# A change to a kernel

A Trainium2 kernel in Tile for eight cores. Each change is traced through the code before it is run; then its result is given, and at the end why.

## The inputs

From the reference program:

~~~python
D_MODEL = 1024
BATCH = 1
SEQ = 512
DEPTH = 1
CTX_LEN = 256
GRID_W = 64
CHUNK = 64
EPS = 1e-6
RET_HEADS = 4
RET_DK = 256
RET_DV = 512
RET_QK = RET_HEADS * RET_DK
RET_V = RET_HEADS * RET_DV
ROPE_THETA = 10000.0
ROPE_FREQS = RET_DK // 4
SSD_INNER = 2 * D_MODEL
SSD_HEADDIM = 64
SSD_HEADS = SSD_INNER // SSD_HEADDIM
SSD_GROUPS = 8
SSD_HPG = SSD_HEADS // SSD_GROUPS
SSD_STATE = 128
SSD_BC = SSD_GROUPS * SSD_STATE
SSD_CONV_W = 5
SSD_CONV_DIM = SSD_INNER + 2 * SSD_BC
SSD_NORM_GROUP = SSD_INNER // SSD_GROUPS
N_BRANCH = 2
IN_SIZES = (RET_QK, RET_QK, RET_V, RET_V, SSD_INNER, SSD_CONV_DIM, 2 * SSD_HEADS, N_BRANCH * D_MODEL)
IN_OFFSETS = tuple(int(o) for o in np.cumsum(IN_SIZES)[:-1])
IN_DIM = int(sum(IN_SIZES))
kernel_name = 'hybrid_retention_ssd_dit_layer'
_first_inputs = setup_float32
~~~

The reference program's inputs, by name, type and shape, before any split over the cores:

~~~text
x: bfloat16 [1, 512, 1024]
c: bfloat16 [1, 1024]
ctx: bfloat16 [1, 256, 1024]
c_ctx: bfloat16 [1024]
w_mod: bfloat16 [1, 1024, 3072]
b_mod: bfloat16 [1, 3072]
norm_pre_w: bfloat16 [1, 1024]
norm_post_w: bfloat16 [1, 1024]
w_in: bfloat16 [1, 1024, 14400]
ret_decay: bfloat16 [1, 2, 4]
ret_gn_w: bfloat16 [1, 2048]
ssd_conv_w: bfloat16 [1, 5, 4096]
ssd_conv_b: bfloat16 [1, 4096]
ssd_dt_bias: bfloat16 [1, 2, 32]
ssd_a_log: bfloat16 [1, 2, 32]
ssd_D: bfloat16 [1, 32]
ssd_norm_w: bfloat16 [1, 2048]
w_ret_o: bfloat16 [1, 2048, 1024]
w_ssd_o: bfloat16 [1, 2048, 1024]
w_out: bfloat16 [1, 1024, 1024]
~~~

## The kernel

This version passes the check below.

~~~python
import numpy as np
import ml_dtypes
import concourse.bass as bass
import concourse.tile as tile
from concourse import mybir
from concourse.libnrt import (
    PhysicalAddress,
    get_dma_mask_from_physical,
    logical_to_physical_core_id,
)
from concourse.kernels.custom_comms.mesh import (
    tile_mesh_allgather_device,
    tile_mesh_alltoall_device,
)
A8 = ("core_a", "core_b", "hbm")
GROUPS = [list(range(8))]
BF = mybir.dt.bfloat16
F32 = mybir.dt.float32
AF = mybir.ActivationFunctionType
ALU = mybir.AluOpType
EPS = 1e-6
def input_shard_spec():
    return {
        "w_mod": (None, None, A8),
        "b_mod": (None, A8),
        "ret_decay": (None, None, ("core_a", "core_b")),
        "ret_gn_w": (None, A8),
        "ssd_dt_bias": (None, None, A8),
        "ssd_a_log": (None, None, A8),
        "ssd_D": (None, A8),
        "ssd_norm_w": (None, A8),
    }
def rope_tables():
    t = np.arange(512)
    inv = 10000.0 ** (-np.arange(64, dtype=np.float64) / 64)
    ang = np.concatenate(
        [np.outer(inv, t // 64), np.outer(inv, t % 64)], axis=0
    )
    return np.concatenate([np.cos(ang), np.sin(ang)], axis=1).astype(ml_dtypes.bfloat16)
def kernel(tc, ins, outs):
    nc = tc.nc
    V, S, G, T, SP = nc.vector, nc.scalar, nc.gpsimd, nc.tensor, nc.sync
    out = outs[0]
    rope_dram = nc.inline_tensor(rope_tables(), name="rope_table")
    pid = nc.partition_id()
    head = pid // 2
    par = pid % 2
    with tc.sbuf_pool(name="sb", bufs=1) as sb, tc.psum_pool(
        name="ps", bufs=1
    ) as pp:
        def sbt(shape, dt, name, bufs=1, tag=None):
            return sb.tile(shape, dt, name=name, tag=tag or name, bufs=bufs)
        def pst(name, dt=F32, cols=512):
            return pp.tile([128, cols], dt, name=name, tag="pj", bufs=5)
        def psx(name, dt=F32, cols=512):
            return pp.tile([128, cols], dt, name=name, tag="px", bufs=3)
        loads = {}
        def gate(load, *after):
            for a in after:
                tc.add_manual_dep(load.ins, a.ins.name, mybir.DependencyInfo(mybir.DependencyClass.Sync, mybir.DependencyReason.DATA), reason="load order")
            return load
        E = mybir.EngineType
        order = tc.manual_schedule(engines={E.PE, E.Activation, E.DVE, E.SP})
        order.__enter__()
        rowsa = sbt([16, 128], BF, "rowsa")
        rowsb = sbt([11, 128], BF, "rowsb")
        rowsc = sbt([12, 128], BF, "rowsc")
        wmod = sbt([128, 8, 384], BF, "wmod", tag="w2")
        xl = sbt([128, 4, 1024], BF, "xl", tag="w0")
        xc = sbt([128, 2, 1024], BF, "xc", tag="zg")
        cwb = sbt([6, 4096], BF, "cwb", tag="w3")
        bcb = sbt([128, 22], BF, "bcb")
        wx = sbt([128, 8, 512], BF, "wx", tag="w1")
        wv = sbt([128, 8, 264], BF, "wv")
        wdt = sbt([128, 8, 64], BF, "wdt")
        xlv = ins["x"][0].rearrange("(a p) d -> p a d", p=128)
        xcv = ins["ctx"][0].rearrange("(a p) d -> p a d", p=128)
        win = ins["w_in"][0].rearrange("(k p) n -> p k n", p=128)
        SP.dma_start(out=rowsa[0:8, :], in_=ins["c"].rearrange("o (a p) -> (o a) p", p=128))
        S.dma_start(out=rowsa[8:16, :], in_=ins["c_ctx"].rearrange("(a p) -> a p", p=128))
        wm1 = SP.dma_start(out=wmod[:], in_=ins["w_mod"][0].rearrange("(k p) n -> p k n", p=128))
        S.dma_start(out=rowsb[0:3, :], in_=ins["b_mod"].rearrange("o (b p) -> (o b) p", p=128))
        SP.dma_start(out=xl[:, 0, :], in_=xlv[:, 0, :])
        S.dma_start(out=rowsb[3:11, :], in_=ins["norm_pre_w"].rearrange("o (a p) -> (o a) p", p=128))
        SP.dma_start(out=xl[:, 1, :], in_=xlv[:, 1, :])
        S.dma_start(out=xl[:, 2, :], in_=xlv[:, 2, :])
        SP.dma_start(out=xl[:, 3, :], in_=xlv[:, 3, :])
        onesf = sbt([128, 128], F32, "onesf")
        V.memset(onesf[:], 1.0)
        idf = sbt([128, 128], F32, "idf")
        warm = sbt([128, 1], F32, "warm")
        S.activation(warm[:], onesf[:, 0:1], AF.Tanh)
        def sel(o, op, sign):
            G.affine_select(out=o[:], in_=onesf[:], pattern=[[-sign, 128]], compare_op=op, fill=0.0, base=0, channel_multiplier=sign)
        sel(idf, ALU.is_equal, 1)
        onesb = sbt([128, 512], BF, "onesb", tag="kperm0")
        V.memset(onesb[:], 1.0)
        ident = sbt([128, 128], BF, "ident")
        V.tensor_copy(ident[:], idf[:])
        negh = sbt([128, 8], F32, "negh")
        V.memset(negh[:], -0.5)
        epsc = sbt([128, 2], F32, "epsc")
        V.memset(epsc[:, 0:1], EPS)
        V.memset(epsc[:, 1:2], 4 * EPS)
        G.dma_start(out=cwb[0:5, :], in_=ins["ssd_conv_w"][0])
        G.dma_start(out=cwb[5:6, :], in_=ins["ssd_conv_b"][:, :])
        ssq = sbt([128, 2, 6], F32, "ssq")
        sqj = sbt([128, 512], BF, "sqj", tag="ssrc")
        sqj2 = sbt([128, 512], BF, "sqj2", tag="srcv")
        rst = sbt([128, 6], F32, "rst")
        diag = sbt([128, 6, 128], BF, "diag")
        hl = sbt([128, 8, 512], BF, "hl")
        hc = sbt([128, 8, 256], BF, "hc")
        scl = sbt([128, 8, 2], F32, "scl")
        def rows_sq(t):
            src = xl[:, t, :] if t < 4 else xc[:, t - 4, :]
            S.activation(sqj[:], src[:, 0:512], AF.Square, accum_out=ssq[:, 0, t : t + 1])
            V.scalar_tensor_tensor(sqj2[:], src[:, 512:1024], 1.0, src[:, 512:1024], ALU.mult, ALU.mult, accum_out=ssq[:, 1, t : t + 1])
        def rows_pow(a, n):
            V.tensor_tensor(ssq[:, 0, a : a + n], ssq[:, 0, a : a + n], ssq[:, 1, a : a + n], ALU.add)
            S.activation(rst[:, a : a + n], ssq[:, 0, a : a + n], AF.Sqrt, bias=epsc[:, 0:1], scale=1.0 / 1024)
            V.reciprocal(rst[:, a : a + n], rst[:, a : a + n])
        def rows_diag(a, n):
            for t in range(a, a + n):
                V.tensor_scalar(diag[:, t, :], ident[:], rst[:, t : t + 1], None, ALU.mult)
        def htr(d, src, n, o):
            p = psx("phl", F32, 128 * n)
            for t in range(n):
                T.matmul(p[:, 128 * t : 128 * t + 128], src[:, t, 128 * d : 128 * d + 128], diag[:, o + t, :], start=True, stop=True)
            return p
        def hev(d, p, dst, c):
            if d % 2 == 0:
                V.tensor_scalar(dst[:, d, :], p[:], scl[:, d, c : c + 1], modv[:, d, c : c + 1], ALU.mult, ALU.add)
            else:
                S.activation(dst[:, d, :], p[:], AF.Identity, bias=modv[:, d, c : c + 1], scale=scl[:, d, c : c + 1])
        pr1 = psx("pr1", BF, 64)
        T.transpose(pr1[:, 0:16], rowsa[:], ident[0:16, 0:16])
        scb = sbt([128, 2, 8], BF, "scb")
        th = sbt([128, 16], F32, "th")
        S.activation(th[:], pr1[:, 0:16], AF.Tanh, scale=0.5)
        S.activation(warm[:], epsc[:, 0:1], AF.Sqrt)
        V.scalar_tensor_tensor(scb[:].rearrange("p a b -> p (a b)"), th[:], 1.0, pr1[:, 0:16], ALU.add, ALU.mult)
        warmp = pst("warmp")
        def warm_pe(n):
            for i in range(n):
                T.matmul(warmp[:], onesb[:, 0:128], onesb[:], start=True, stop=True)
        warm_pe(5)
        pm = psx("pm", F32, 8)
        for b in range(3):
            for k in range(8):
                T.matmul(pm[:, 2 * b : 2 * b + 2], wmod[:, k, 128 * b : 128 * b + 128], scb[:, :, k], start=(k == 0), stop=(k == 7))
        pr1b = psx("pr1b", BF, 64)
        T.transpose(pr1b[:, 0:11], rowsb[:], ident[0:11, 0:11])
        v1b = sbt([128, 11], F32, "v1b")
        V.tensor_copy(v1b[:], pr1b[:, 0:11])
        mods = sbt([128, 3, 2], F32, "mods")
        warm_pe(11)
        modi = V.scalar_tensor_tensor(mods[:], pm[:, 0:6].rearrange("p (a b) -> p a b", b=2), 0.5, v1b[:, 0:3].unsqueeze(2).to_broadcast([128, 3, 2]), ALU.mult, ALU.add)
        moda = sbt([128, 8, 6], F32, "moda")
        tile_mesh_allgather_device(tc, moda[:], mods[:].rearrange("p a b -> p (a b)"), "R p f -> S p R f", replica_groups=GROUPS, stream="mod")
        modv = moda[:].rearrange("p r (b c) -> p (r b) c", c=2)
        lastsend = [modi]
        modtrig = tc.last_collective.last_trigger
        queue = []
        def load(o, i, depth=2):
            d = SP.dma_start(out=o, in_=i)
            if len(queue) < depth:
                gate(d, lastsend[0])
            else:
                gate(d, queue[-depth])
            queue.append(d)
        for t in range(2):
            gate(SP.dma_start(out=xc[:, t, :], in_=xcv[:, t, :]), wm1)
        load(wx[:, :, 0:256], win[:, :, bass.ds(pid * 256 + 8192, 256)], 4)
        load(wx[:, :, 256:384], win[:, :, bass.ds(pid * 128 + 10240, 128)], 4)
        load(wx[:, :, 384:512], win[:, :, bass.ds(pid * 128 + 11264, 128)], 4)
        SP.dma_start(out=bcb[:, 0:8], in_=ins["ssd_dt_bias"].rearrange("o a b -> (o a b)").partition_broadcast(128))
        SP.dma_start(out=bcb[:, 8:16], in_=ins["ssd_a_log"].rearrange("o a b -> (o a b)").partition_broadcast(128))
        load(wdt[:], win[:, :, 12288:12352], 4)
        load(wv[:, :, 0:256], win[:, :, bass.ds(pid * 256 + 2048, 256)], 4)
        SP.dma_start(out=bcb[:, 16:20], in_=ins["ssd_D"].rearrange("o a -> (o a)").partition_broadcast(128))
        SP.dma_start(out=bcb[:, 20:22], in_=ins["ret_decay"].rearrange("o a b -> (o a b)").partition_broadcast(128))
        wkq = sbt([128, 2, 8, 256], BF, "wkq", tag="w3")
        wk, wq = wkq[:, 0], wkq[:, 1]
        load(wk, win[:, :, bass.ds(head * 256 + 1024, 256)], 4)
        load(wq, win[:, :, bass.ds(head * 256, 256)], 4)
        rope = sbt([128, 2, 256], BF, "rope", tag="rsrc")
        load(rope[:], rope_dram[:, :].rearrange("p (a t) -> p a t", a=2)[:, :, bass.ds(par * 256, 256)], 4)
        wzg = sbt([128, 8, 512], BF, "wzg")
        load(wzg[:, :, 0:256], win[:, :, bass.ds(pid * 256 + 6144, 256)], 4)
        load(wzg[:, :, 256:512], win[:, :, bass.ds(pid * 256 + 4096, 256)], 4)
        SP.dma_start(out=rowsc[0:8, :], in_=ins["norm_post_w"].rearrange("o (a p) -> (o a) p", p=128))
        SP.dma_start(out=rowsc[8:10, :], in_=ins["ret_gn_w"].rearrange("o (a p) -> (o a) p", p=128))
        SP.dma_start(out=rowsc[10:12, :], in_=ins["ssd_norm_w"].rearrange("o (a p) -> (o a) p", p=128))
        wgt = sbt([128, 8, 256], BF, "wgt")
        load(wgt[:, :, 0:128], win[:, :, bass.ds(pid * 128 + 12352, 128)], 4)
        load(wgt[:, :, 128:256], win[:, :, bass.ds(pid * 128 + 13376, 128)], 4)
        wso = sbt([128, 16, 1024], BF, "wso")
        wsov = ins["w_ssd_o"][0].rearrange("(k p) n -> p k n", p=128)
        wrov = ins["w_ret_o"][0].rearrange("(k p) n -> p k n", p=128)
        wov = ins["w_out"][0].rearrange("(k p) n -> p k n", p=128)
        for i in range(8):
            load(wso[:, 2 * i : 2 * i + 2, :], wsov[:, 2 * i : 2 * i + 2, :])
        for t in range(4):
            rows_sq(t)
        rows_pow(0, 4)
        rows_diag(0, 4)
        V.scalar_tensor_tensor(scl[:], modv[:, 8:16, :], 1.0, v1b[:, 3:11].unsqueeze(2).to_broadcast([128, 8, 2]), ALU.add, ALU.mult)
        cwx = sbt([6, 512], BF, "cwx")
        V.tensor_copy(cwx[:, 0:256], cwb[:, bass.ds(pid * 256, 256)])
        V.tensor_copy(cwx[:, 256:384], cwb[:, bass.ds(pid * 128 + 2048, 128)])
        V.tensor_copy(cwx[:, 384:512], cwb[:, bass.ds(pid * 128 + 3072, 128)])
        pxl = [pst(f"pxl{ct}") for ct in range(2)]
        ph = {}
        for d in range(3):
            ph[d] = htr(d, xl, 4, 0)
        for d in range(8):
            hev(d, ph[d], hl, 0)
            for ct in range(2):
                T.matmul(pxl[ct][:], wx[:, d, 128 * ct : 128 * ct + 128], hl[:, d, :], start=(d == 0), stop=(d == 7))
            if d + 3 < 8:
                ph[d + 3] = htr(d + 3, xl, 4, 0)
        mgt = sbt([128, 128], F32, "mgt")
        mlt = sbt([128, 128], F32, "mlt")
        mle = sbt([128, 128], F32, "mle")
        mge = sbt([128, 128], F32, "mge")
        half = sbt([128, 128], F32, "half")
        ui = sbt([128, 896], F32, "ui")
        with tc.issue_after(modtrig.ins):
            sel(mgt, ALU.is_gt, 1)
            sel(mge, ALU.is_ge, 1)
            sel(mlt, ALU.is_gt, -1)
            sel(mle, ALU.is_ge, -1)
            G.memset(half[:], 0.0)
            for a in range(2):
                for b in range(2):
                    G.tensor_copy(half[64 * a : 64 * a + 64, 64 * b : 64 * b + 64], idf[64 * a : 64 * a + 64, 64 * a : 64 * a + 64])
            G.iota(ui[:], pattern=[[1, 896]], base=-384, channel_multiplier=-1, allow_small_or_imprecise_dtypes=True)
        pr2 = psx("pr2", BF, 64)
        for ct in range(4):
            T.transpose(pr2[:, 6 * ct : 6 * ct + 6], cwx[:, 128 * ct : 128 * ct + 128], ident[0:6, 0:6])
        v2 = sbt([128, 4, 6], F32, "v2")
        V.tensor_copy(v2[:].rearrange("p a b -> p (a b)"), pr2[:, 0:24])
        dgw = sbt([128, 20, 128], BF, "dgw", tag="xw")
        for ct in range(4):
            G.tensor_tensor(dgw[:, 5 * ct : 5 * ct + 5, :], ident[:].unsqueeze(1).to_broadcast([128, 5, 128]), v2[:, ct, 0:5].unsqueeze(2).to_broadcast([128, 5, 128]), ALU.mult)
        act = [sbt([128, 768 if ct < 3 else 512], BF, f"act{ct}") for ct in range(4)]
        raws, rawcs = {}, {}
        def xl_mm(ct):
            p = pst("pxl")
            for k in range(8):
                T.matmul(p[:], wx[:, k, 128 * ct : 128 * ct + 128], hl[:, k, :], start=(k == 0), stop=(k == 7))
            return p
        def xl_ev(ct, p):
            raw = sbt([128, 516], BF, f"raw{ct}", 4, tag="raw")
            G.memset(raw[:, 0:2], 0.0)
            G.memset(raw[:, 514:516], 0.0)
            (S.copy if ct % 2 else V.tensor_copy)(raw[:, 2:514], p[:])
            raws[ct] = raw
        def xc_mm(ct):
            p = pst("pxc", F32, 256)
            for k in range(8):
                T.matmul(p[:], wx[:, k, 128 * ct : 128 * ct + 128], hc[:, k, :], start=(k == 0), stop=(k == 7))
            rawc = sbt([128, 260], BF, f"rawc{ct}", 3, tag="rawc")
            G.memset(rawc[:, 0:2], 0.0)
            G.memset(rawc[:, 258:260], 0.0)
            V.tensor_copy(rawc[:, 2:258], p[:])
            rawcs[ct] = rawc
        def conv_dve(ct):
            acc = sbt([128, 512], F32, "cacc", tag="tb")
            V.tensor_scalar(acc[:], raws[ct][:, 0:512], v2[:, ct, 0:1], None, ALU.mult)
            for k in range(1, 5):
                o = acc[:] if k < 4 else act[ct][:, 256:768]
                V.scalar_tensor_tensor(o, raws[ct][:, k : k + 512], v2[:, ct, k : k + 1], acc[:], ALU.mult, ALU.add)
        def conv_dve_silu(ct):
            S.activation(act[ct][:, 256:768], act[ct][:, 256:768], AF.Silu, bias=v2[:, ct, 5:6])
        def conv(ct):
            a, nt = act[ct], (768 if ct < 3 else 512)
            q = pst("pcv")
            for k in range(5):
                T.matmul(q[:], dgw[:, 5 * ct + k, :], raws[ct][:, k : k + 512], start=(k == 0), stop=(k == 4))
            S.activation(a[:, nt - 512 : nt], q[:], AF.Silu, bias=v2[:, ct, 5:6])
        def convc(ct):
            q = pst("pcvc", F32, 256)
            for k in range(5):
                T.matmul(q[:], dgw[:, 5 * ct + k, :], rawcs[ct][:, k : k + 256], start=(k == 0), stop=(k == 4))
            S.activation(act[ct][:, 0:256], q[:], AF.Silu, bias=v2[:, ct, 5:6])
        bcf = sbt([128, 22], F32, "bcf")
        vt = sbt([128, 6, 256], BF, "vt")
        dtr = sbt([128, 6, 8], F32, "dtr")
        def vproj(t):
            p = pst("pv", F32, 264)
            for k in range(8):
                lh = hc[:, k, 128 * t : 128 * t + 128] if t < 2 else hl[:, k, 128 * (t - 2) : 128 * (t - 2) + 128]
                T.matmul(p[:], lh, wv[:, k, :], start=(k == 0), stop=(k == 7))
            S.copy(vt[:, t, :], p[:, 0:256])
            V.tensor_tensor(dtr[:, t, :], p[:, 256:264], bcf[:, 0:8], ALU.add)
        perms = {}
        def perm(w, nm):
            res = []
            for b in range(2):
                o = sbt([128, 8, 128], BF, f"{nm}perm{b}", tag=f"{nm}perm{b}")
                V.tensor_copy(o[:].rearrange("p k (a f) -> p k a f", a=2), w.rearrange("p k (a b f) -> p k b a f", a=2, b=2)[:, :, b])
                res.append(o)
            perms[nm] = res
        rows_sq(4)
        rows_sq(5)
        rows_pow(4, 2)
        rows_diag(4, 2)
        p2 = xl_mm(2)
        xl_ev(0, pxl[0])
        xl_ev(1, pxl[1])
        xl_ev(2, p2)
        V.tensor_copy(bcf[:], bcb[:])
        ph = {}
        for d in range(3):
            ph[d] = htr(d, xc, 2, 4)
        p3 = pst("pxl")
        for d in range(8):
            hev(d, ph[d], hc, 1)
            T.matmul(p3[:], wx[:, d, 384:512], hl[:, d, :], start=(d == 0), stop=(d == 7))
            if d + 3 < 8:
                ph[d + 3] = htr(d + 3, xc, 2, 4)
        V.tensor_copy(wv[:, :, 256:260], wdt[:, :, bass.ds(pid * 4, 4)])
        V.tensor_copy(wv[:, :, 260:264], wdt[:, :, bass.ds(pid * 4 + 32, 4)])
        xl_ev(3, p3)
        perm(wk, "k")
        perm(wq, "q")
        mgtb = sbt([128, 128], BF, "mgtb")
        mltb = sbt([128, 128], BF, "mltb")
        mleb = sbt([128, 128], BF, "mleb")
        mgeb = sbt([128, 128], BF, "mgeb")
        for o, i in ((mgtb, mgt), (mltb, mlt), (mleb, mle), (mgeb, mge)):
            V.tensor_copy(o[:], i[:])
        dgD = sbt([128, 4, 128], BF, "dgD")
        for h in range(4):
            V.tensor_scalar(dgD[:, h, :], ident[:], bcf[:, 16 + h : 17 + h], None, ALU.mult)
        conv_dve(0)
        vproj(2)
        vproj(3)
        conv_dve(1)
        vproj(4)
        vproj(5)
        vproj(0)
        vproj(1)
        mine = sbt([128, 1280], BF, "mine")
        kqx = sbt([128, 2, 1280], BF, "kqx")
        cos, sin = rope[:, 0, :], rope[:, 1, :]
        qkraw = {}
        def qk_mm(nm, b):
            p = pst("pqk", F32, 384)
            for k in range(8):
                T.matmul(p[:, 0:256], perms[nm][b][:, k, :], hl[:, k, bass.ds(par * 256, 256)], start=(k == 0), stop=(k == 7))
            if nm == "k":
                for k in range(8):
                    T.matmul(p[:, 256:384], perms[nm][b][:, k, :], hc[:, k, bass.ds(par * 128, 128)], start=(k == 0), stop=(k == 7))
                S.copy(mine[:, 384 * b : 384 * b + 128], p[:, 256:384])
            r = sbt([128, 256], BF, f"{nm}raw{b}")
            S.copy(r[:], p[:, 0:256])
            qkraw[nm, b] = r
        def qk_rope(nm):
            for b in range(2):
                o = 384 * b + 128 if nm == "k" else 768 + 256 * b
                t1 = sbt([128, 256], BF, "ropet", 2)
                t2 = sbt([128, 256], BF, "ropet", 2)
                V.tensor_tensor(t1[:], qkraw[nm, b][:], cos, ALU.mult)
                V.tensor_tensor(t2[:], qkraw[nm, 1 - b][:], sin, ALU.mult)
                V.tensor_tensor(mine[:, o : o + 256], t1[:], t2[:], ALU.subtract if b == 0 else ALU.add)
        dtf = dtr[:].rearrange("p a b -> p (a b)")
        dt = sbt([128, 6, 8], F32, "dt")
        S.activation(dt[:].rearrange("p a b -> p (a b)"), dtf, AF.Softplus)
        lg = sbt([128, 2], F32, "lg")
        S.activation(lg[:], bcf[:, 20:22], AF.Softplus, scale=-1.0)
        negA = sbt([128, 8], F32, "negA")
        S.activation(negA[:], bcf[:, 8:16], AF.Exp)
        av = sbt([128, 6, 8], F32, "av")
        V.scalar_tensor_tensor(av[:], dt[:], -1.0, negA[:].unsqueeze(1).to_broadcast([128, 6, 8]), ALU.mult, ALU.mult)
        qk_mm("k", 0)
        qk_mm("k", 1)
        qk_rope("k")
        qk_mm("q", 0)
        qk_mm("q", 1)
        xc_mm(0)
        xc_mm(1)
        pcs = psx("pcs", F32, 144)
        T.matmul(pcs[:, 0:24], mgt[:], av[:, :, 0:4], start=True, stop=True)
        T.matmul(pcs[:, 24:48], mlt[:], av[:, :, 4:8], start=True, stop=True)
        T.matmul(pcs[:, 48:72], mle[:], av[:, :, 0:4], start=True, stop=True)
        T.matmul(pcs[:, 72:96], mge[:], av[:, :, 4:8], start=True, stop=True)
        T.matmul(pcs[:, 96:144], onesf[:], av[:].rearrange("p a b -> p (a b)"), start=True, stop=True)
        ee = sbt([128, 144], F32, "ee")
        S.activation(ee[:], pcs[:], AF.Exp)
        wfb = sbt([128, 6, 2, 4], F32, "wfb")
        eev = ee[:, 0:48].rearrange("p (d c h) -> p c d h", d=2, c=6)
        V.tensor_tensor(wfb[:], eev, dt[:].rearrange("p c (d h) -> p c d h", d=2), ALU.mult)
        eiv = ee[:, 48:96].rearrange("p (d c h) -> p c d h", d=2, c=6)
        etot = ee[:, 96:144].rearrange("p (c d h) -> p c d h", c=6, d=2)
        ddt = sbt([128, 6, 4], F32, "ddt")
        V.tensor_tensor(ddt[:], dt[:, :, 0:4], dt[:, :, 4:8], ALU.subtract)
        nlb = sbt([128, 1], F32, "nlb")
        V.tensor_copy(nlb[:], lg[:, 1:2])
        lnq = -float(np.log(16.0))
        bfc = sbt([128, 3], F32, "bfc")
        V.tensor_scalar(lg[:], lg[:], -1.0, None, ALU.mult)
        V.memset(bfc[:, 2:3], lnq)
        V.tensor_scalar(bfc[:, 0:1], lg[:, 0:1], 256.0, lnq, ALU.mult, ALU.add)
        V.tensor_scalar(bfc[:, 1:2], lg[:, 1:2], 512.0, lnq, ALU.mult, ALU.add)
        tu = sbt([128, 896], F32, "tu")
        tb = sbt([128, 896], F32, "tb")
        V.tensor_scalar(tu[:], ui[:], 0.0, lg[:, 0:1], ALU.max, ALU.mult)
        V.tensor_scalar(tb[:], ui[:], 0.0, nlb[:, 0:1], ALU.min, ALU.mult)
        V.tensor_tensor(tu[:], tu[:], tb[:], ALU.add)
        xc_mm(2)
        qk_rope("q")
        dl = sbt([128, 896], BF, "dl")
        S.activation(dl[:], tu[:], AF.Exp, bias=bfc[:, 2:3])
        df = sbt([128, 640], F32, "df", tag="tu")
        db = sbt([128, 640], F32, "db", tag="tb")
        S.activation(df[:], ui[:, 256:896], AF.Exp, bias=bfc[:, 0:1], scale=lg[:, 0:1])
        S.activation(db[:], ui[:, 256:896], AF.Exp, bias=bfc[:, 1:2], scale=nlb[:, 0:1])
        dc = sbt([128, 640], BF, "dc")
        V.tensor_tensor(dc[:], df[:], db[:], ALU.add)
        mms, mmt = {}, {}
        def mmul(c):
            cc = c + 2
            if c % 2 == 0:
                mmt[c // 2] = sbt([128, 2, 4, 128], BF, f"mm{c // 2}", tag=f"qperm{c // 2}")
            mm = mmt[c // 2][:, c % 2]
            for h in range(4):
                V.tensor_scalar(mm[:, h, :], mleb[:], ddt[:, cc, h : h + 1], dt[:, cc, 4 + h : 5 + h], ALU.mult, ALU.add)
            mms[c] = mm
        for c in range(4):
            mmul(c)
        order.__exit__(None, None, None)
        with tc.collective(replica_groups=GROUPS, shared_outs=[kqx[:]], sems=1, stream="kq") as cc:
            (recv,) = cc.sems
            for arm in tc.SwitchCoreId([E.Pool]):
                rank = arm.logical % 8
                pair = [logical_to_physical_core_id(arm.logical - rank % 2 + r, arm.node_id_4, trn_type="TRN2") for r in range(2)]
                got = 0
                for r in (1 - rank % 2, rank % 2):
                    to = PhysicalAddress.from_phys(pair[r])
                    cc.remote_dma(kqx[:, rank % 2, :], mine[:], remote_sem=recv, pid=to.pnc, routing_id=to.rid, dma_engine_mask=get_dma_mask_from_physical(pair[rank % 2], pair[r]))
                    got += bin(get_dma_mask_from_physical(pair[r], pair[rank % 2])).count("1")
                cc.wait_inc(recv, got, acquire=[kqx[:]])
        order = tc.manual_schedule(engines={E.PE, E.Activation, E.DVE, E.SP})
        order.__enter__()
        conv_dve_silu(0)
        conv_dve_silu(1)
        xs0, xs1, bT, cT = act
        conv(2)
        convc(0)
        convc(1)
        convc(2)
        conv(3)
        xst = sbt([128, 6, 256], BF, "xst")
        bt = sbt([128, 6, 128], BF, "bt")
        xw = sbt([128, 6, 2, 256], BF, "xw")
        def tok(c):
            p = psx("ptr", BF, 384)
            T.transpose(p[:, 0:128], xs0[:, 128 * c : 128 * c + 128], ident[:])
            T.transpose(p[:, 128:256], xs1[:, 128 * c : 128 * c + 128], ident[:])
            T.transpose(p[:, 256:384], bT[:, 128 * c : 128 * c + 128], ident[:])
            S.copy(xst[:, c, :], p[:, 0:256])
            V.tensor_copy(bt[:, c, :], p[:, 256:384])
        def weigh(c, eng):
            lo, hi = (0, 1) if c == 2 else ((1, 2) if c == 5 else (0, 2))
            eng.tensor_tensor(
                xw[:, c, lo:hi].rearrange("p d (h e) -> p d h e", h=4),
                xst[:, c, :].rearrange("p (h e) -> p h e", h=4).unsqueeze(1).to_broadcast([128, hi - lo, 4, 64]),
                wfb[:, c, lo:hi].unsqueeze(3).to_broadcast([128, hi - lo, 4, 64]),
                ALU.mult,
            )
        pin = [sbt([128, 2, 4, 128], BF, f"pin{i}", tag=f"kperm{i}") for i in range(2)]
        les = {}
        def seg(c):
            cc = c + 2
            rf = sbt([128, 4, 128], BF, "rf", 4)
            rb = sbt([128, 4, 128], BF, "rb", 4)
            G.tensor_tensor(rf[:], mleb[:].unsqueeze(1).to_broadcast([128, 4, 128]), av[:, cc, 0:4].unsqueeze(2).to_broadcast([128, 4, 128]), ALU.mult)
            G.tensor_tensor(rb[:], mgeb[:].unsqueeze(1).to_broadcast([128, 4, 128]), av[:, cc, 4:8].unsqueeze(2).to_broadcast([128, 4, 128]), ALU.mult)
            p = pst("pseg")
            T.matmul(p[:], mgtb[:], rf[:].rearrange("p h i -> p (h i)"), start=True, stop=False)
            T.matmul(p[:], mltb[:], rb[:].rearrange("p h i -> p (h i)"), start=False, stop=True)
            le = sbt([128, 4, 128], BF, "le", 4)
            S.activation(le[:].rearrange("p h i -> p (h i)"), p[:], AF.Exp)
            les[c] = le
        def segmul(c):
            mm = mms[c]
            V.tensor_tensor(mm, mm, ssc[:, c, :].unsqueeze(1).to_broadcast([128, 4, 128]), ALU.mult)
            V.tensor_tensor(pin[c // 2][:, c % 2], mm, les[c][:], ALU.mult)
        st = sbt([128, 4, 2, 256], BF, "st")
        s0 = sbt([128, 2, 256], BF, "s0")
        def contr(c, d):
            p = psx("pct", F32, 256)
            T.matmul(p[:], bt[:, c, :], xw[:, c, d, :], start=True, stop=True)
            return p
        def bch(c, d):
            return etot[:, c, d].unsqueeze(2).to_broadcast([128, 4, 64])
        def hv(ap):
            return ap.rearrange("p (h e) -> p h e", h=4)
        def state0(d):
            p = contr((0, 1)[d], d)
            V.tensor_copy(s0[:, d, :], p[:])
        def step(i, d):
            tgts = [2, 3, 4, 5] if d == 0 else [5, 4, 3, 2]
            c = ([1 - d] + tgts[:3])[i]
            prev = s0[:, d, :] if i == 0 else st[:, tgts[i - 1] - 2, d, :]
            p = contr(c, d)
            tm = sbt([128, 256], BF, "stm", 4)
            V.tensor_tensor(hv(tm[:]), hv(prev), bch(c, d), ALU.mult)
            V.tensor_tensor(st[:, tgts[i] - 2, d, :], tm[:], p[:], ALU.add)
        zg = sbt([128, 4, 512], BF, "zg")
        def zgproj(t):
            p = pst("pzg")
            for k in range(8):
                T.matmul(p[:], hl[:, k, 128 * t : 128 * t + 128], wzg[:, k, :], start=(k == 0), stop=(k == 7))
            S.activation(zg[:, t, :], p[:], AF.Silu)
        pr = sbt([128, 6, 512], BF, "pr")
        def score(j):
            p = pst("psc")
            for b in range(2):
                hf, o = (j, 384 * b) if j < 2 else ((j - 2) // 2, 384 * b + 128 + 128 * (j % 2))
                T.matmul(p[:], kqx[:, hf, o : o + 128], kqx[:, :, 768 + 256 * b : 1024 + 256 * b], start=(b == 0), stop=(b == 1))
            if j < 2:
                o = 128 - 128 * j
                dec = dc[:, o : o + 512]
            else:
                o = 384 - 128 * (j - 2)
                dec = dl[:, o : o + 512]
            V.tensor_tensor(pr[:, j, :], p[:], dec, ALU.mult)
        tok(0)
        tok(1)
        weigh(0, V)
        weigh(1, V)
        tok(2)
        tok(5)
        seg(0)
        seg(1)
        pS = psx("pS")
        for c in range(4):
            T.matmul(pS[:, 128 * c : 128 * c + 128], bT[:, 256 + 128 * c : 384 + 128 * c], cT[:, 128 * c : 128 * c + 128], start=True, stop=True)
        ssc = sbt([128, 4, 128], BF, "ssc")
        S.copy(ssc[:].rearrange("p c i -> p (c i)"), pS[:])
        score(2)
        state0(0)
        state0(1)
        score(3)
        tok(3)
        tok(4)
        weigh(3, G)
        weigh(4, G)
        step(0, 0)
        step(0, 1)
        score(4)
        score(5)
        weigh(2, V)
        weigh(5, V)
        seg(2)
        seg(3)
        step(1, 0)
        step(1, 1)
        score(0)
        score(1)
        zgproj(0)
        step(2, 0)
        step(2, 1)
        zgproj(1)
        step(3, 0)
        step(3, 1)
        zgproj(2)
        for c in range(4):
            segmul(c)
        pr1c = psx("pr1c", BF, 64)
        T.transpose(pr1c[:, 0:12], rowsc[:], ident[0:12, 0:12])
        v1c = sbt([128, 12], F32, "v1c")
        V.tensor_copy(v1c[:], pr1c[:, 0:12])
        yr = sbt([128, 4, 256], BF, "yr", tag="tb")
        stt = sbt([128, 8], F32, "stt")
        sj = sbt([128, 256], BF, "sj", 2)
        def pv(i):
            p = psx("ppv", F32, 256)
            for j in range(6):
                T.matmul(p[:], pr[:, j, 128 * i : 128 * i + 128], vt[:, j, :], start=(j == 0), stop=(j == 5))
            S.activation(yr[:, i, :], p[:], AF.Identity, accum_out=stt[:, i : i + 1])
            S.activation(sj[:], p[:], AF.Square, accum_out=stt[:, 4 + i : 5 + i])
        for i in range(4):
            pv(i)
        sta = sbt([128, 8, 8], F32, "sta")
        tile_mesh_allgather_device(tc, sta[:], stt[:], "R p f -> S p R f", replica_groups=GROUPS, stream="stat")
        zgproj(3)
        wro = [sbt([128, 4, 1024], BF, f"wro{i}", tag=f"w{i}") for i in range(4)]
        wo = [sbt([128, 2, 1024], BF, f"wo{i}", tag=t) for i, t in ((2, "hc"), (3, "wv"))]
        for i in range(2):
            load(wo[i][:], wov[:, 4 + 2 * i : 6 + 2 * i, :])
        wz = sbt([128, 4, 1024], BF, "wz", tag="wzg")
        for i in range(8):
            load(wro[i // 2][:, 2 * (i % 2) : 2 * (i % 2) + 2, :], wrov[:, 2 * i : 2 * i + 2, :])
        xres = sbt([128, 512], BF, "xres")
        for hf in range(2):
            load(xres[64 * hf : 64 * hf + 64, :], ins["x"][0][bass.ds(pid * 64, 64), 512 * hf : 512 * hf + 512])
        for i in range(2):
            load(wz[:, 2 * i : 2 * i + 2, :], wov[:, 2 * i : 2 * i + 2, :])
        gw = sbt([128, 8], BF, "gw")
        V.tensor_tensor(gw[:], modv[:, 16:24, 0], v1c[:, 0:8], ALU.mult)
        pgw = psx("pgw")
        for b in range(8):
            hf = b // 4
            T.matmul(pgw[64 * hf : 64 * hf + 64, 128 * (b % 4) : 128 * (b % 4) + 128], gw[:, b : b + 1].to_broadcast([128, 64]), ident[:], start=True, stop=True)
        gwb = sbt([128, 512], F32, "gwb", tag="qperm0")
        S.copy(gwb[:], pgw[:])
        yz = sbt([128, 4, 256], BF, "yz", tag="tu")
        sq2 = sbt([128, 4], F32, "sq2")
        rs2 = sbt([128, 4], F32, "rs2")
        yis = {}
        def inter(c):
            p = psx("pin_")
            T.matmul(p[:], cT[:, 128 * c : 128 * c + 128], st[:, c].rearrange("p d f -> p (d f)"), start=True, stop=True)
            yi = sbt([128, 2, 256], BF, "yi", 2)
            V.tensor_tensor(
                yi[:].rearrange("p d (h e) -> p d h e", h=4),
                p[:].rearrange("p (d h e) -> p d h e", d=2, h=4),
                eiv[:, c + 2].unsqueeze(3).to_broadcast([128, 2, 4, 64]),
                ALU.mult,
            )
            yis[c] = yi
        def yout(c):
            py = psx("py", F32, 256)
            yi = yis[c]
            for h in range(4):
                hs = slice(64 * h, 64 * h + 64)
                T.matmul(py[:, hs], pin[c // 2][:, c % 2, h, :], xst[:, c + 2, hs], start=(h == 0), stop=False)
                T.matmul(py[:, hs], dgD[:, h, :], xst[:, c + 2, hs], start=False, stop=False)
            T.matmul(py[:], ident[:], yi[:, 0, :], start=False, stop=False)
            T.matmul(py[:], ident[:], yi[:, 1, :], start=False, stop=True)
            V.tensor_tensor(yz[:, c, :], py[:], zg[:, c, 0:256], ALU.mult)
            S.activation(sj[:], yz[:, c, :], AF.Square, accum_out=sq2[:, c : c + 1])
        inter(0)
        inter(1)
        for c in range(4):
            yout(c)
            if c + 2 < 4:
                inter(c + 2)
        V.tensor_scalar(sq2[:], sq2[:], 1.0 / 256, EPS, ALU.mult, ALU.add)
        G.tensor_tensor(rs2[:], sq2[:], negh[:, 0:4], ALU.pow)
        ssrc = sbt([128, 8, 2, 64], BF, "ssrc")
        srcv = sbt([128, 8, 128], BF, "srcv")
        rsrc = sbt([128, 8, 2, 64], BF, "rsrc")
        rrcv = sbt([128, 8, 128], BF, "rrcv", tag="qperm1")
        def transpose_out(y, dst, wcol):
            for kt in range(2):
                p = psx("pto", BF, 512)
                for c in range(4):
                    T.transpose(p[:, 128 * c : 128 * c + 128], y[:, c, 128 * kt : 128 * kt + 128], ident[:])
                pv_, w = p[:].rearrange("p (s t) -> p s t", t=64), v1c[:, 8 + wcol + kt : 9 + wcol + kt]
                if kt == 0:
                    V.tensor_scalar(dst[:, :, kt, :], pv_, w, None, ALU.mult)
                else:
                    S.activation(dst[:, :, kt, :], pv_, AF.Copy, scale=w)
        gsrc = sbt([128, 8, 2, 64], BF, "gsrc", tag="mine")
        grcv = sbt([128, 8, 128], BF, "grcv")
        def gateproj(b):
            p = pst("pgt")
            for k in range(8):
                T.matmul(p[:], wgt[:, k, 128 * b : 128 * b + 128], hl[:, k, :], start=(k == 0), stop=(k == 7))
            S.activation(gsrc[:, :, b, :], p[:].rearrange("p (s t) -> p s t", t=64), AF.Tanh, scale=0.5)
        pst2 = sbt([128, 2, 8], F32, "pst2")
        V.tensor_copy(pst2[:], sta[:, bass.ds(head * 2, 2), :])
        mom = sbt([128, 8], F32, "mom")
        V.tensor_tensor(mom[:], pst2[:, 0, :], pst2[:, 1, :], ALU.add)
        V.tensor_scalar(mom[:], mom[:], 1.0 / 512, None, ALU.mult)
        var = sbt([128, 4], F32, "var")
        V.tensor_tensor(var[:], mom[:, 0:4], mom[:, 0:4], ALU.mult)
        V.scalar_tensor_tensor(var[:], mom[:, 4:8], EPS, var[:], ALU.add, ALU.subtract)
        rs3 = sbt([128, 4], F32, "rs3")
        G.tensor_tensor(rs3[:], var[:], negh[:, 0:4], ALU.pow)
        for c in range(4):
            V.tensor_scalar(yz[:, c, :], yz[:, c, :], rs2[:, c : c + 1], None, ALU.mult)
        gateproj(0)
        transpose_out(yz, ssrc, 2)
        tile_mesh_alltoall_device(tc, srcv[:], ssrc[:].rearrange("p s b t -> p s (b t)"), replica_groups=GROUPS, stream="ssd")
        for i in range(4):
            V.tensor_scalar(yr[:, i, :], yr[:, i, :], mom[:, i : i + 1], rs3[:, i : i + 1], ALU.subtract, ALU.mult)
            V.tensor_tensor(yr[:, i, :], yr[:, i, :], zg[:, i, 256:512], ALU.mult)
        gateproj(1)
        tile_mesh_alltoall_device(tc, grcv[:], gsrc[:].rearrange("p s b t -> p s (b t)"), replica_groups=GROUPS, stream="gate")
        transpose_out(yr, rsrc, 0)
        tile_mesh_alltoall_device(tc, rrcv[:], rsrc[:].rearrange("p s b t -> p s (b t)"), replica_groups=GROUPS, stream="ret")
        gv = grcv[:].rearrange("p r (b t) -> p r b t", b=2)
        def oproj(w, rcv, b, nm, lo, hi, o, p):
            for ct in range(lo, hi):
                for k in range(16):
                    T.matmul(p[:, 64 * ct : 64 * ct + 64], w[k // 4][:, k % 4, 128 * ct : 128 * ct + 128], rcv[:, k // 2, 64 * (k % 2) : 64 * (k % 2) + 64], start=(k == 0), stop=(k == 15))
            V.scalar_tensor_tensor(o[:, lo:hi, :], gv[:, lo:hi, b, :], 1.0, p[:, 64 * lo : 64 * hi].rearrange("p (c t) -> p c t", t=64), ALU.add, ALU.mult)
        os_ = sbt([128, 8, 64], BF, "os_", 4, tag="le")
        or_ = sbt([128, 8, 64], BF, "or_", 4, tag="le")
        mg = sbt([128, 8, 64], BF, "mg", 4, tag="le")
        oproj([wso[:, 4 * i : 4 * i + 4, :] for i in range(4)], srcv, 1, "pos", 0, 8, os_, pst("pos"))
        S.activation(warm[:], epsc[:, 0:1], AF.Sqrt)
        por = [pst("por0"), pst("por1")]
        po = pst("po")
        def wout(lo, hi):
            V.tensor_tensor(mg[:, lo:hi, :], os_[:, lo:hi, :], or_[:, lo:hi, :], ALU.add)
            for ct in range(lo, hi):
                for hf in range(2):
                    T.matmul(po[64 * hf : 64 * hf + 64, :], mg[:, ct, :], (wz[:, ct] if ct < 4 else wo[ct // 2 - 2][:, ct % 2])[:, 512 * hf : 512 * hf + 512], start=(ct == 0), stop=(ct == 7))
        oproj(wro, rrcv, 0, "por", 0, 6, or_, por[0])
        oproj(wro, rrcv, 0, "por", 6, 8, or_, por[1])
        wout(0, 6)
        wout(6, 8)
        so = sbt([128, 1], F32, "so")
        oj = sbt([128, 512], BF, "oj", tag="kraw0")
        S.activation(oj[:], po[:], AF.Square, accum_out=so[:])
        of = sbt([128, 512], F32, "of", tag="wgt")
        V.tensor_tensor(of[:], po[:], gwb[:], ALU.mult)
        pss = psx("pss", F32, 2)
        T.matmul(pss[:, 0:1], half[:], so[:], start=True, stop=True)
        rs4 = sbt([128, 1], F32, "rs4")
        S.activation(rs4[:], pss[:, 0:1], AF.Sqrt, bias=epsc[:, 1:2], scale=1.0 / 1024)
        V.reciprocal(rs4[:], rs4[:])
        ob = sbt([128, 512], BF, "ob", 4, tag="le")
        V.scalar_tensor_tensor(ob[:], of[:], rs4[:, 0:1], xres[:], ALU.mult, ALU.add)
        oa = sbt([128, 8, 512], BF, "oa", tag="wso")
        order.__exit__(None, None, None)
        with tc.collective(replica_groups=GROUPS, shared_outs=[oa[:]], sems=1, stream="out") as cc:
            (recv,) = cc.sems
            for arm in tc.SwitchCoreId([E.Pool]):
                rank = arm.logical % 8
                first = logical_to_physical_core_id(arm.logical - rank, arm.node_id_4, trn_type="TRN2")
                node = [logical_to_physical_core_id(arm.logical - rank + r, arm.node_id_4, trn_type="TRN2") for r in range(8)]
                masks = [get_dma_mask_from_physical(p, first) for p in node]
                to = PhysicalAddress.from_phys(first)
                cc.remote_dma(oa[:, rank, :], ob[:], remote_sem=recv, pid=to.pnc, routing_id=to.rid, dma_engine_mask=masks[rank])
                if rank == 0:
                    cc.wait_inc(recv, sum(bin(m).count("1") for m in masks), acquire=[oa[:]])
        ov = out[0].rearrange("(r t) (h c) -> h t r c", t=64, h=2)
        with tc.If(pid == 0):
            SP.dma_start(out=ov[0], in_=oa[0:64])
            S.dma_start(out=ov[1], in_=oa[64:128])
~~~

## The check

Each version is built for the chip and then run in the instruction-level simulator with its race detector on. The run must end, and the outputs must be finite and agree with the reference within bounds. A version can fail by a data race, a semaphore race, a deadlock, NaN or inf, wrong values, a read of memory that it has not written, or a refusal by the build. The simulator fills memory that was never written with NaN and refuses most reads of bytes that still belong to an earlier tile. Tile gives a tile its slot at its first write; tiles of one tag take their slots in the order in which the code first writes them, while other ready work may be reordered; a deadlock over slots is found when the kernel is built. The race detector takes semaphore waits and drains, with what follows from them, as order. Queue order serves between TensorE's matmuls and transposes, except in the row-tile case below; on another engine it does not order a compute instruction's write after an earlier compute instruction's read, whatever the distance. It also counts as data races, when nothing orders them, two engines on one PSUM bank and 32-partition quadrant, reads included; two matmuls from different row tiles of one tiling mode into one bank and quadrant; and two Pool instructions in which different Q7 cores both read or both write the same 16 partitions, the cores being counted from each operand's start partition. A wait on an engine's compute instruction covers its earlier compute instructions. Most reads of SBUF or PSUM bytes last written under another tensor's name are refused, padding included.

## Change 1, to the kernel above

~~~diff
--- before.py
+++ after.py
@@ -267,7 +267,7 @@
             V.tensor_copy(rawc[:, 2:258], p[:])
             rawcs[ct] = rawc
         def conv_dve(ct):
-            acc = sbt([128, 512], F32, "cacc", tag="tb")
+            acc = sbt([128, 512], F32, "cacc", tag="st")
             V.tensor_scalar(acc[:], raws[ct][:, 0:512], v2[:, ct, 0:1], None, ALU.mult)
             for k in range(1, 5):
                 o = acc[:] if k < 4 else act[ct][:, 256:768]
@@ -338,7 +338,6 @@
         conv_dve(0)
         vproj(2)
         vproj(3)
-        conv_dve(1)
         vproj(4)
         vproj(5)
         vproj(0)
@@ -377,11 +376,22 @@
         V.scalar_tensor_tensor(av[:], dt[:], -1.0, negA[:].unsqueeze(1).to_broadcast([128, 6, 8]), ALU.mult, ALU.mult)
         qk_mm("k", 0)
         qk_mm("k", 1)
+        nlb = sbt([128, 1], F32, "nlb")
+        V.tensor_copy(nlb[:], lg[:, 1:2])
+        lnq = -float(np.log(16.0))
+        bfc = sbt([128, 3], F32, "bfc")
+        V.tensor_scalar(lg[:], lg[:], -1.0, None, ALU.mult)
+        V.memset(bfc[:, 2:3], lnq)
+        V.tensor_scalar(bfc[:, 0:1], lg[:, 0:1], 256.0, lnq, ALU.mult, ALU.add)
+        V.tensor_scalar(bfc[:, 1:2], lg[:, 1:2], 512.0, lnq, ALU.mult, ALU.add)
+        tu = sbt([128, 896], F32, "tu")
+        tb = sbt([128, 896], F32, "tb")
+        V.tensor_scalar(tu[:], ui[:], 0.0, lg[:, 0:1], ALU.max, ALU.mult)
+        V.tensor_scalar(tb[:], ui[:], 0.0, nlb[:, 0:1], ALU.min, ALU.mult)
+        V.tensor_tensor(tu[:], tu[:], tb[:], ALU.add)
+        qk_mm("q", 0)
         qk_rope("k")
-        qk_mm("q", 0)
         qk_mm("q", 1)
-        xc_mm(0)
-        xc_mm(1)
         pcs = psx("pcs", F32, 144)
         T.matmul(pcs[:, 0:24], mgt[:], av[:, :, 0:4], start=True, stop=True)
         T.matmul(pcs[:, 24:48], mlt[:], av[:, :, 4:8], start=True, stop=True)
@@ -397,21 +407,6 @@
         etot = ee[:, 96:144].rearrange("p (c d h) -> p c d h", c=6, d=2)
         ddt = sbt([128, 6, 4], F32, "ddt")
         V.tensor_tensor(ddt[:], dt[:, :, 0:4], dt[:, :, 4:8], ALU.subtract)
-        nlb = sbt([128, 1], F32, "nlb")
-        V.tensor_copy(nlb[:], lg[:, 1:2])
-        lnq = -float(np.log(16.0))
-        bfc = sbt([128, 3], F32, "bfc")
-        V.tensor_scalar(lg[:], lg[:], -1.0, None, ALU.mult)
-        V.memset(bfc[:, 2:3], lnq)
-        V.tensor_scalar(bfc[:, 0:1], lg[:, 0:1], 256.0, lnq, ALU.mult, ALU.add)
-        V.tensor_scalar(bfc[:, 1:2], lg[:, 1:2], 512.0, lnq, ALU.mult, ALU.add)
-        tu = sbt([128, 896], F32, "tu")
-        tb = sbt([128, 896], F32, "tb")
-        V.tensor_scalar(tu[:], ui[:], 0.0, lg[:, 0:1], ALU.max, ALU.mult)
-        V.tensor_scalar(tb[:], ui[:], 0.0, nlb[:, 0:1], ALU.min, ALU.mult)
-        V.tensor_tensor(tu[:], tu[:], tb[:], ALU.add)
-        xc_mm(2)
-        qk_rope("q")
         dl = sbt([128, 896], BF, "dl")
         S.activation(dl[:], tu[:], AF.Exp, bias=bfc[:, 2:3])
         df = sbt([128, 640], F32, "df", tag="tu")
@@ -419,6 +414,11 @@
         S.activation(df[:], ui[:, 256:896], AF.Exp, bias=bfc[:, 0:1], scale=lg[:, 0:1])
         S.activation(db[:], ui[:, 256:896], AF.Exp, bias=bfc[:, 1:2], scale=nlb[:, 0:1])
         dc = sbt([128, 640], BF, "dc")
+        qk_rope("q")
+        xc_mm(0)
+        xc_mm(1)
+        xc_mm(2)
+        conv_dve(1)
         V.tensor_tensor(dc[:], df[:], db[:], ALU.add)
         mms, mmt = {}, {}
         def mmul(c):
@@ -431,7 +431,6 @@
             mms[c] = mm
         for c in range(4):
             mmul(c)
-        order.__exit__(None, None, None)
         with tc.collective(replica_groups=GROUPS, shared_outs=[kqx[:]], sems=1, stream="kq") as cc:
             (recv,) = cc.sems
             for arm in tc.SwitchCoreId([E.Pool]):
@@ -443,16 +442,14 @@
                     cc.remote_dma(kqx[:, rank % 2, :], mine[:], remote_sem=recv, pid=to.pnc, routing_id=to.rid, dma_engine_mask=get_dma_mask_from_physical(pair[rank % 2], pair[r]))
                     got += bin(get_dma_mask_from_physical(pair[r], pair[rank % 2])).count("1")
                 cc.wait_inc(recv, got, acquire=[kqx[:]])
-        order = tc.manual_schedule(engines={E.PE, E.Activation, E.DVE, E.SP})
-        order.__enter__()
         conv_dve_silu(0)
-        conv_dve_silu(1)
-        xs0, xs1, bT, cT = act
         conv(2)
         convc(0)
         convc(1)
         convc(2)
         conv(3)
+        conv_dve_silu(1)
+        xs0, xs1, bT, cT = act
         xst = sbt([128, 6, 256], BF, "xst")
         bt = sbt([128, 6, 128], BF, "bt")
         xw = sbt([128, 6, 2, 256], BF, "xw")
@@ -535,6 +532,8 @@
         weigh(1, V)
         tok(2)
         tok(5)
+        weigh(2, V)
+        weigh(5, V)
         seg(0)
         seg(1)
         pS = psx("pS")
@@ -554,8 +553,6 @@
         step(0, 1)
         score(4)
         score(5)
-        weigh(2, V)
-        weigh(5, V)
         seg(2)
         seg(3)
         step(1, 0)
~~~

### Trace

1. Hunks in order.
 - `cacc` moves from tag "tb" to tag "st".
 - `conv_dve(1)` leaves its place after `vproj(3)`.
 - The `nlb`/`bfc`/`tu`/`tb` block moves up, between `qk_mm("k", 1)` and `qk_mm("q", 0)`; `qk_rope("k")` now follows `qk_mm("q", 0)`; `xc_mm(0..2)`, `qk_rope("q")` and `conv_dve(1)` move below `dc`'s allocation (PSUM tag "pj", SBUF tags "rawc", "ropet", "st").
 - The schedule's exit and re-entry around the "kq" collective go.
 - `conv_dve_silu(1)` and the `act` unpacking move after `conv(3)`.
 - `weigh(2, V)` and `weigh(5, V)` move up to follow `tok(5)`.

2. Tag "st", one slot. First writes in code order: `cacc` of ct 0 (512 × 4 = 2048 B), `cacc` of ct 1, then `st` (4·2·256·2 = 4096 B), first written by the last line of `step(0, 0)`. All three writers are on DVE, in that code order, and the last reader of each `cacc` is the k = 4 instruction of its own `conv_dve`. The slot keeps 4096 B. Every byte read is written first: `tensor_scalar` fills all 512 columns.

3. Tag "tb" now holds `tb`, `db`, `yr`; its size is still 896 × 4 = 3584 B. `tb` is last read by the `tu` add on DVE; `db` is written by ACT afterwards and read by the `dc` add; `yr` comes in `pv`, much later. Does `conv_dve(1)`, now between `db`'s write and the `dc` add, overwrite `db`? It would have under the old tag; under "st" it does not touch it.

4. The moved decay block reads `lg` and `ui`. `lg` comes from the Softplus printed before `qk_mm("k", 0)`, `ui` from the iota on Pool issued long before. `nlb` still copies `lg` column 1 before the multiply by -1.0, so the sign is retained. `bfc` and `tu` have the same operands.

5. Can the ordered queues form a cycle?
 - PE: k0, k1, q0, q1, `pcs`, then pxc 0, 1, 2.
 - ACT: Softplus, negA Exp, k and q copies, `ee`, `dl`, `df`, `db`.
 - DVE: `av`, the `tu` block, rope k, `wfb`, `ddt`, rope q, three `rawc` copies, `conv_dve(1)`, `dc`, `mmul`.
 `dl` needs `tu`, which needs only Softplus and iota. `df` takes "tu" after `dl` reads it, the preceding ACT instruction. `wfb` needs `ee`, which needs `pcs`, which needs `av`, earlier on DVE. Each arrow points backwards.

6. "pj", five slots: pxc0 takes the slot of `vproj(1)`, pxc1 of k0, pxc2 of k1. Those are freed by ACT copies and the `dtr` add, all before the new positions. `conv(2)`, `convc(0)` and `convc(1)` take q0, q1 and pxc0's slots; pxc0's is freed by its DVE copy, which waits on no conv. No circle.

7. Rope: "ropet" has two slots, written and read on DVE. `qk_rope("k")` reads only the k raws; `qk_rope("q")` follows both q copies. All of `mine` is written: 0:128 and 384:512 by ACT, the rest by the ropes.

8. The collective inside the ordered region. Its remote DMA and wait are on Pool, which is absent from `engines={E.PE, E.Activation, E.DVE, E.SP}`. Could Pool's wait stall the `rawc` memsets, and with them the peer's send? The send depends on `mine`, hence on rope q, ahead of the `rawc` copies on DVE; a late memset cannot hold back any core's `mine`. `score` reads `kqx` under `acquire=[kqx[:]]`. The "mod" all-gather already sits inside such a region, so a collective there is not a new kind of statement; whether the helper is built the same way is not printed.

9. `act[1]`: `conv_dve(1)` writes columns 256:768, Silu rewrites them, and `convc(1)` writes 0:256, disjoint. `tok(0)` reads `xs1` only after the unpacking; `tok(2)` reads columns 256:384, after Silu on ACT. `raws[1]` lives longer, but tag "raw" has four slots for four tiles.

10. `weigh(2, V)` writes `xw[:, 2, 0:1]`, `weigh(5, V)` writes `xw[:, 5, 1:2]`; their `xst` rows come from `tok(2)` and `tok(5)`, printed above. `xw` shares its tag with `dgw`, but `weigh(0, V)` already waits for the convs. Readers `contr(2, 0)` and `contr(5, 1)` are in `step(1, ...)`, later. Pool's slices 3 and 4 are separate bytes.

11. Nothing failing was found. The riskiest places are `conv_dve(1)` running while `db` is live, closed by `tag="st"`, and the collective inside the ordered region, closed by `mine` being complete before the `rawc` copies. The forecast is a pass, with the residue on the builder's handling of that region.

Verdict before the run: it passes the check (chance of passing: 85 in 100).

### Result

The version passed the check.

## Why change 1 passed

A near version deadlocked:

~~~text
concourse.bass_interp.DeadlockException: Deadlock detected!
Tile oa_3068 (needed by I-3071, InstRemoteDMABroadcastHostgenTriggerAnt from kernel.py::722) is waiting for a slot of tag 'wso' of pool 'sb' (bufs=1); all of that tag's slots are held by wso_242.
Tile cacc_705 (needed by I-706, InstTensorScalarPtr from kernel.py::271) is waiting for a slot of tag 'tb' of pool 'sb' (bufs=1); all of that tag's slots are held by db_652.
Tile wz_2578 (needed by I-2590, InstDMACopy from kernel.py::166) is waiting for a slot of tag 'wzg' of pool 'sb' (bufs=1); all of that tag's slots are held by wzg_233.
[cut]
~~~

From that version to this one:

~~~diff
--- before.py
+++ after.py
@@ -268,5 +268,5 @@
             rawcs[ct] = rawc
         def conv_dve(ct):
-            acc = sbt([128, 512], F32, "cacc", tag="tb")
+            acc = sbt([128, 512], F32, "cacc", tag="st")
             V.tensor_scalar(acc[:], raws[ct][:, 0:512], v2[:, ct, 0:1], None, ALU.mult)
             for k in range(1, 5):
~~~

The change puts `conv_dve(1)` before the `dc` add, `V.tensor_tensor(dc[:], df[:], db[:], ALU.add)`, which is the last reader of `db`. `db` holds the single slot of tag "tb". The line `acc = sbt([128, 512], F32, "cacc", tag="st")` keeps the scratch tile out of that slot.

The near version has `tag="tb"` there, and its message reads "cacc_705 ... is waiting for a slot of tag 'tb' ... held by db_652". DVE is in the manual schedule, so `cacc` waits for a release that only the later `dc` add, behind it on the same engine, can give. That rule comes from the code and the message. The `oa`/`wso` and `wz`/`wzg` lines likely follow from the stop: the last readers of `wso` and `wzg` come later. This is a build-time deadlock, so nothing would reach a chip.

Under "st" the previous holder is `cacc` of ct 0, whose last reader precedes on DVE, and `st` is first written in `step(0, 0)`, after both. In the kernel before the change, `conv_dve(1)` with tag "tb" stood ahead of the `tb` block and of `db`, which protected it.

The trace in hindsight. The forecast was right. Step 2 decided it, by ordering the three holders of "st"; step 3 found the right place, with a false consequence. Step 3, "It would have under the old tag": `cacc` would not overwrite `db`; it would wait for the slot and deadlock, as the near version did. Step 8, "Its remote DMA and wait are on Pool": `cc.wait_inc` by default only declares a count and itself holds no engine; later accesses of `kqx` wait. Step 8 also left the helper's handling inside the ordered region open, as not printed; the pass settles that the collective builds and runs there.

To carry over. When a block is moved within a manually ordered engine, list for each one-slot tag it allocates the current holder and that holder's last reader: a last reader later on the same engine is a build-time deadlock, not an overwrite.
